# A change to a kernel

A Trainium2 kernel in raw Bass. Each change is traced through the code before it is run; then its result is given, and at the end why.

## The inputs

From the reference program:

~~~python
D_MODEL = 1024
BATCH = 1
SEQ = 512
DEPTH = 1
N_MEM = 256
Q_BLOCK = 128
RMS_EPS = 1e-6
NEG_INF = -1e30
ROPE_THETA = 10000.0
POS_OFFSET_MAX = 1024
DIFF_HEADS = 8
DIFF_HALF_DIM = 32
DIFF_V_DIM = 2 * DIFF_HALF_DIM
DIFF_QK_WIDTH = DIFF_HEADS * 2 * DIFF_HALF_DIM
DIFF_WIDTH = DIFF_HEADS * DIFF_V_DIM
MLA_HEADS = 8
MLA_Q_RANK = 256
MLA_KV_RANK = 128
MLA_NOPE_DIM = 64
MLA_ROPE_DIM = 32
MLA_QK_DIM = MLA_NOPE_DIM + MLA_ROPE_DIM
MLA_V_DIM = 64
MLA_WIDTH = MLA_HEADS * MLA_V_DIM
MIX_WIDTH = DIFF_WIDTH + MLA_WIDTH
IN_SPLITS = (DIFF_QK_WIDTH,
             2 * DIFF_QK_WIDTH,
             2 * DIFF_QK_WIDTH + DIFF_WIDTH,
             2 * DIFF_QK_WIDTH + DIFF_WIDTH + MLA_Q_RANK,
             2 * DIFF_QK_WIDTH + DIFF_WIDTH + MLA_Q_RANK + MLA_KV_RANK)
IN_PROJ_WIDTH = IN_SPLITS[-1] + MLA_ROPE_DIM
MEM_HEADS = 4
MEM_HEAD_DIM = 128
MEM_WIDTH = MEM_HEADS * MEM_HEAD_DIM
N_GROUPS = 4
EXPERTS_PER_GROUP = 8
N_EXPERTS = N_GROUPS * EXPERTS_PER_GROUP
def setup_inputs(seed=0):
    out = dict(first_inputs(seed))
    for name, value in second_inputs(seed + 1).items():
        if name != "x":
            out[name + "_2"] = value
    return out
def setup_inputs(seed=0):
    import zlib
    import numpy as np
    out = dict(_drawn_inputs(seed))
    spreads = {}
    factors = {'diff_lambda_q2': 3.245,
     'diff_lambda_k2': 7.009,
     'norm_cross_g': 8.0,
     'norm_mem_g': 5.101,
     'b_group_router': 5.846,
     'b_expert_router': 3.158,
     'ln_mix_2': 3.029,
     'ln_ffn_2': 2.937,
     'ln_mem_2': 8.0,
     'gdn_norm_2': 5.245,
     'swa_sinks_2': 35.524,
     'ln_kv_2': 8.0}
    for name, (base, spread) in spreads.items():
        noise = np.random.default_rng([zlib.crc32(name.encode()), seed]).standard_normal(out[name].shape)
        drawn = base * np.exp(spread * noise) if base else spread * noise
        out[name] = jnp.asarray(drawn.astype(out[name].dtype))
    for name, factor in factors.items():
        out[name] = (out[name] * factor).astype(out[name].dtype)
    return out
~~~

## The kernel

This version passes the check below. Parts that the changes do not touch are left out, as marked.

~~~python
import math
from collections import defaultdict
from contextlib import ExitStack
import concourse.bass as bass
import numpy as np
from concourse import mybir
F32 = mybir.dt.float32
F32R = mybir.dt.float32r
I32 = mybir.dt.int32
U32 = mybir.dt.uint32
ALU = mybir.AluOpType
ACT = mybir.ActivationFunctionType
AX_X = mybir.AxisListType.X
P = 128
S = 512
D = 1024
KT = D // P
QT = S // P
# ... lines 19 to 21 left out
DIFF_HEADS, DIFF_HALF, DIFF_V = 8, 32, 64
# ... lines 23 to 32 left out
GDN_HEADS, GDN_D = 6, 128
GDN_W = GDN_HEADS * GDN_D
CONV_K = 4
SWA_HEADS, SWA_KV, SWA_DH, SWA_ROT = 12, 2, 64, 16
D_FF = 2816
FF_TILES = D_FF // P
FF_PARTS = (8, 7, 7)
RING, SPLIT, BANKS = 6, 3, 2
CONST = {}
# ... lines 42 to 45 left out
    CONST[_n] = (_w, _k)
    _w += _k
CONST_W = _w
C_INV_MLA, C_SIGN_MLA, C_INV_SWA, C_SIGN_SWA, C_TOKEN, C_EPS = range(6)
# ... lines 50 to 69 left out
BASE = {}
# ... lines 71 to 76 left out
STAGE_OF = {_s[0]: _s for _s in STAGES}
TILE = [_s for _s in STAGES for _ in range(_s[1])]
class Events:
    def __init__(self, nc, ctx, plan):
        self.nc, self.ctx, self.plan = nc, ctx, plan
        self.sems, self.count, self.seen, self.waited = {}, {}, {}, {}
# ... lines 83 to 86 left out
    def done(self, ins, name, label=None, by=1):
        ins.then_inc(self.sem(name), by)
        self.count[name] = self.count.get(name, 0) + by
        if label is not None:
            self.seen[name, label] = self.count[name]
    def wait(self, eng, name, value):
        if self.waited.get((id(eng), name), 0) < value:
            eng.wait_ge(self.sem(name), value)
            self.waited[id(eng), name] = value
    def need(self, eng, name, label):
        self.wait(eng, name, self.plan[name, label])
    def step(self, eng, ins, name, label=None):
        self.done(ins, name, label)
        self.wait(eng, name, self.count[name])
MARKS = []
def program(nc, a, plan, stop=None):
    with ExitStack() as ctx:
        ev = Events(nc, ctx, plan)
        done, need, step = ev.done, ev.need, ev.step
        at = [16512]
        def place(name, shape, dt, where=None):
            size = int(np.prod(shape[1:])) * 4
            off = at[0] if where is None else where
            if where is None:
                at[0] += -(-size // 32) * 32
            return nc.alloc_sbuf_tensor_at(name, shape, dt, offset=off), off
        X, _ = place("x", [P, KT, S], F32)
        AR, ar_at = place("split_acts", [P, 32, S], F32R)
        AF, _ = place("split_acts_as_f32", [P, 32, S], F32, ar_at)
        WRAW, _ = place("w_raw", [P, RING, 1024], F32)
        WH, _ = place("w_high", [P, SPLIT, 1024], F32R)
        WL, _ = place("w_low", [P, SPLIT, 1024], F32R)
        H, _ = place("h", [P, 8, S], F32)
        SC, sc_at = place("scratch", [P, 2, S], F32)
        G, g_at = place("g", [P, 24, S], F32)
# ... lines 122 to 127 stand in the diff
        ps = [ctx.enter_context(nc.psum_tensor(f"ps{i}", [P, 512], F32)) for i in range(8)]
        ps_lin, ps_s, ps_t, ps_o, ps_m = ps[0:2], ps[2:4], ps[4:6], ps[6], ps[7]
        def const(name, rows=P):
            o, w = CONST[name]
            return CB[0:rows, o:o + w]
        def col(i, rows=slice(0, P)):
            o = CONST["cols"][0] + i
            return CB[rows, o:o + 1]
        def vec(name, i=0, n=1, rows=slice(0, P)):
            o = VEC[name][0] + i
            return VB[rows, o:o + n]
        ident = const("ident")
# ... lines 140 to 146 left out
        def wait_evac(eng, t):
            eng.wait_ge(evacuated[t % BANKS], t // BANKS + 1)
        def wait_stage_evac(eng, name, upto=None):
            last = BASE[name] + (STAGE_OF[name][1] if upto is None else upto) - 1
            for t in (last - 1, last):
                if t >= BASE[name]:
                    wait_evac(eng, t)
        def wait_products(eng, name):
            eng.wait_ge(tile_done, BASE[name] + STAGE_OF[name][1])
# ... lines 156 to 171 left out
            def __init__(self, name, high, low, ready, take_act=None, take_dve=None, before=None):
                self.name, self.high, self.low, self.ready = name, high, low, ready
                self.take_act, self.take_dve, self.before = take_act, take_dve, before
                _, self.nt, self.kt, self.m, self.n = STAGE_OF[name]
                self.base = BASE[name]
# ... lines 177 to 210 left out
            def __init__(self, t0):
                self.t0 = t0
# ... lines 213 to 226 left out
            return take
# ... lines 228 to 253 stand in the diff
                    if k == 0 and self.wait_dst:
                        self.wait_dst(act)
                    need(act, "norm_dve", (self.name, "h", k))
# ... lines 257 to 275 stand in the diff
                if self.high is not None:
                    self.lower(dve, self.kt - 1)
            def lower(self, dve, k):
                need(dve, "norm_act", (self.name, "high", k))
# ... lines 280 to 297 stand in the diff
            def tensor(self, pe):
# ... lines 299 to 309 left out
            def ready(self, k):
                return "split_dve", (self.name, k)
        class On:
            def __init__(self, tensor=None, scalar=None, vector=None, gpsimd=None, sync=None):
                nothing = lambda eng: None
                self.tensor, self.scalar, self.vector = tensor or nothing, scalar or nothing, vector or nothing
                self.gpsimd, self.sync = gpsimd or nothing, sync or nothing
        turns = {"n": 0}
        class Transposes:
            def __init__(self, name, groups, wait_first=None):
                self.name, self.groups, self.wait_first = name, groups, wait_first
                self.t0 = turns["n"]
                turns["n"] += len(groups)
# ... lines 323 to 349 left out
        class Attention:
            def __init__(self, name, heads, kind, scale, scores, width, probs, turned, pv, out, wait_scores, wait_v, wait_out=None, keys=None):
                self.name, self.heads, self.kind, self.scale = name, heads, kind, scale
                self.scores, self.width, self.probs, self.turned = scores, width, probs, turned
                self.pv, self.out, self.wait_scores, self.wait_v = pv, out, wait_scores, wait_v
                self.wait_out, self.keys = wait_out, keys
                self.maps = 2 if kind == "alibi" else 1
                self.m0, self.u0, self.h0 = att_m["n"], turns["n"], att_h["n"]
                att_m["n"] += heads * QT * self.maps
                turns["n"] += heads * QT
                att_h["n"] += heads
                self.units = [(h, i) for h in range(heads) for i in range(QT)]
# ... lines 362 to 382 left out
            def pe_turn(self, pe, n):
# ... lines 384 to 388 left out
                src = self.prob(n * self.maps)
                nb = self.width(i) // P
                for b in range(nb):
                    last = pe.transpose(ps_t[u % 2][:, b * P:(b + 1) * P], src[:, b * P:(b + 1) * P], ident)
                done(last, "turn_pe", u)
            def pe_values(self, pe, h):
# ... lines 395 to 400 stand in the diff
                rows, plan_ = self.pv(h)
                for lhs, (slot, src, q0, q1), first, lastk in plan_:
                    last = pe.matmul(ps_o[rows, q0:q1], lhs, self.turned[h % 2][:, slot, src:src + q1 - q0],
# ... lines 404 to 504 left out
        LAM = COL[:, 32:33]
        DIST_OFF = [P * (i * (i + 1) // 2) for i in range(QT + 1)]
        dist = AF[:, 20:23, :].rearrange("p k s -> p (k s)")
# ... lines 508 to 543 stand in the diff
            for n in names:
                ev.wait(eng, "ld_" + n, 16)
        lam_v = VEC["lam"][0]
        def early_vector(dve):
            load_waits(dve, "const", "vec", "pos", "posc")
            for i in range(2):
                step(dve, dve.tensor_tensor_reduce(out=SC[:, 0, 32 * i:32 * i + 32],
                                                   in0=vec("lam", 64 * i, 32), in1=vec("lam", 64 * i + 32, 32),
                                                   scale=1.0, scalar=0.0, op0=ALU.mult, op1=ALU.add,
# ... lines 553 to 574 left out
            def __init__(self, name, pos, inv, sign, cos, sin, wait):
                self.name, self.pos, self.inv, self.sign = name, pos, inv, sign
                self.cos, self.sin, self.wait = cos, sin, wait
# ... lines 578 to 605 left out
        class Rope:
            def __init__(self, name, tiles, rows, perm, cos, sin, waits):
                self.name, self.tiles, self.rows, self.perm = name, tiles, rows, perm
                self.cos, self.sin, self.waits = cos, sin, waits
            def tensor(self, pe):
# ... lines 611 to 616 stand in the diff
                    done(pe.matmul(ps_m[0:self.rows, :], self.perm[0:self.rows, 0:self.rows],
                                   self.tiles[k], start=True, stop=True), "rope_pe", (self.name, k))
            def scalar(self, act):
                pass
            def vector(self, dve):
                r = slice(0, self.rows)
                for k, x in enumerate(self.tiles):
                    need(dve, "rope_pe", (self.name, k))
                    s = SC[r, k % 2, :]
                    step(dve, dve.tensor_tensor(s, ps_m[r, :], self.sin[r, :], ALU.mult), "rope_dve",
                         (self.name, "swap", k))
                    step(dve, dve.tensor_tensor(x, x, self.cos[r, :], ALU.mult), "rope_dve")
                    step(dve, dve.tensor_tensor(x, x, s, ALU.add), "rope_dve", (self.name, k))
        hi = lambda k: AR[:, k, :]
        lo = lambda k: AR[:, 8 + k, :]
        x_tile = lambda k: X[:, k, :]
        h_tile = lambda k: H[:, k, :]
        fl = []
        cos_m, sin_m = g(20), g(21)
        fl.append(On(scalar=early_scalar, vector=early_vector))
        fl.append(Angles("mla", GI[:, 16, :], col(C_INV_MLA), col(C_SIGN_MLA), cos_m, sin_m,
                         lambda e: load_waits(e, "pos")))
        n_mix = Norm("mix", KT, S, x_tile, lambda k: vec("norm_mix", k), h_tile, hi, lo,
                     lambda e: load_waits(e, "x", "const", "vec"))
# ... lines 641 to 660 left out
        diff = Attention("diff", DIFF_HEADS, "alibi", DIFF_HALF ** -0.5, diff_scores, grow, probs4, turned4,
                         causal_pv(lambda h, j: G[:, 8 + j, h * 64:(h + 1) * 64]),
                         lambda h: H[out_rows(h), h // 2, :],
                         lambda e: wait_stage_evac(e, "in", 8), lambda e: None,
                         wait_out=lambda e: wait_products(e, "kpe"))
        fl.append(diff)
        last_head = lambda att: (lambda e: need(e, "att_act", ("out", att.h0 + att.heads - 1)))
# ... lines 668 to 681 left out
        fl.append(On(vector=kpe_tile))
# ... lines 683 to 697 left out
        fl.append(On(scalar=spread_kpe))
        mla = Attention("mla", MLA_HEADS, "causal", MLA_QK ** -0.5,
                        lambda h, i, r: (AF[0:96, 16 + h, i * P:(i + 1) * P], AF[0:96, 24 + h, 0:(i + 1) * P]),
                        grow, probs4, turned4, causal_pv(lambda h, j: G[:, 4 + j, h * 64:(h + 1) * 64]),
                        lambda h: H[out_rows(h), 4 + h // 2, :],
                        lambda e: (need(e, "mla_act", "keys"), need(e, "rope_dve", ("mla_q", MLA_HEADS - 1))),
                        lambda e: None)
        fl.append(mla)
# ... lines 706 to 719 stand in the diff
        mh = AR[:, 16:20, :].rearrange("p k (a s) -> p (k a) s", a=2)
        ml = AR[:, 20:24, :].rearrange("p k (a s) -> p (k a) s", a=2)
# ... lines 722 to 732 stand in the diff
        fl.append(Linear("memq", hi, lo, n_cross.ready, taker(lambda j: g(4 + j))))
# ... lines 734 to 737 left out
        cross = Attention("cross", MEM_HEADS, "full", MEM_DH1 ** -0.5,
# ... lines 739 to 742 left out
                          h_tile, lambda e: wait_stage_evac(e, "memq"), lambda e: None,
# ... lines 744 to 750 stand in the diff
        fl.append(n_ffn)
        GU32, _ = place("g_as_uint", [P, 24, S], U32, g_at)
        RW = G[:, 0, 0:KT * 36].rearrange("p (k c) -> p k c", c=36)
        LG = G[:, 1, 0:QT * 36].rearrange("p (t c) -> p t c", c=36)
# ... lines 755 to 759 left out
        BOTH = G[:, 2, 256:384].rearrange("p (t e) -> p t e", e=32)
# ... lines 761 to 769 left out
        BLK_E, N_BLK = GI[0:1, 19, 0:NBC], GI[0:1, 19, 48:49]
# ... lines 771 to 776 stand in the diff
                    last = pe.matmul(ps_m[:, i * 36:(i + 1) * 36], H[:, k, i * P:(i + 1) * P], RW[:, k, :],
                                     start=(k == 0), stop=(k == KT - 1))
            done(last, "route_pe", "logits")
# ... lines 780 to 784 left out
            for j in range(QT):
                last = pe.matmul(ps_m[:, 128:160], const("ones"), BOTH[:, j, :], start=(j == 0), stop=(j == QT - 1))
# ... lines 787 to 834 left out
            st(dve.tensor_tensor_scan(END, const("ones")[:, 0:32], NBF, 0.0, ALU.mult, ALU.add))
# ... lines 836 to 860 left out
        fl.append(On(tensor=router_tensor, scalar=router_scalar, vector=router_vector))
# ... lines 862 to 873 left out
        XB = G[:, 12:14, :].rearrange("p k s -> p (k s)")
        YB = G[:, 14:16, :]
        SG, HID = G[:, 16, 0:256], G[:, 16, 256:512]
        XH = AR[:, 0:2, :].rearrange("p k s -> p (k s)")
        XL = AR[:, 2:4, :].rearrange("p k s -> p (k s)")
        HH, HL = AR[:, 4, 0:256], AR[:, 5, 0:256]
# ... lines 880 to 931 left out
        def moe_tensor(pe):
# ... lines 933 to 937 left out
            with pe.Fori(0, cnt) as b:
                pe.wait_ge(x_low, 2 * b + 2)
                for p in range(4):
# ... lines 941 to 947 left out
                    last.then_inc(m_done, 1)
# ... lines 949 to 952 left out
                last.then_inc(h_turned, 1)
                pe.wait_ge(h_low, b + 1)
                for k in range(2):
                    pe.wait_ge(m_low, 6 * b + k + 11)
                    hs = slice(k * P, (k + 1) * P)
                    for n in range(2):
# ... lines 959 to 961 left out
                        last = pe.matmul(ps_y[n][:, :], HL[:, hs], whm(4 + k)[:, w], start=False, stop=(k == 1))
                    last.then_inc(m_done, 1)
        def moe_scalar(act):
            cnt = n_blocks(act)
            act.wait_ge(tile_done, MOE_AT)
            moe_high(act, 0, 0)
# ... lines 968 to 973 stand in the diff
                act.activation(SG, ps_gu[:, 0:256], ACT.Silu).then_inc(m_silu, 1)
                x_split_high(act, b + 1)
                act.wait_ge(h_turned, b + 1)
                act.activation(HH, ps_m[:, 0:256], ACT.Copy).then_inc(h_high, 1)
# ... lines 978 to 985 left out
        def moe_vector(dve):
# ... lines 987 to 991 left out
            with dve.Fori(0, cnt) as b:
# ... lines 993 to 998 left out
                dve.tensor_tensor(HL, ps_m[:, 0:256], HH.bitcast(F32), ALU.subtract).then_inc(h_low, 1)
# ... lines 1000 to 1048 left out
        YG = lambda i, q: G[:, 4 * (i % 2) + 2 * q:4 * (i % 2) + 2 * q + 2, :].rearrange("p k s -> p (k s)")
        fl.append(On(tensor=moe_tensor, scalar=moe_scalar, vector=moe_vector, gpsimd=moe_gpsimd))
        def combine_vector(dve):
            for i in range(QT):
                ev.wait(dve, f"ld_y{i}", 32)
# ... lines 1054 to 1062 left out
        def combine_tensor(pe):
            for i in range(QT):
                need(pe, "comb_dve", ("sum", i))
                for q in range(2):
                    if i:
                        need(pe, "comb_dve", ("x", i - 1, q))
                    for c in range(4):
                        k = 4 * q + c
                        last = pe.transpose(ps_s[q][:, c * P:(c + 1) * P], YG(i, 0)[:, k * P:(k + 1) * P], ident)
                    done(last, "comb_pe", (i, q))
        fl.append(On(tensor=combine_tensor, vector=combine_vector))
        moe_through = lambda e: need(e, "comb_dve", ("x", QT - 1, 1))
        cuts["moe"] = (len(fl), moe_through, MOE_AT)
# ... lines 1076 to 1081 stand in the diff
        ml2 = AR[:, 28:32, :].rearrange("p k (a s) -> p (k a) s", a=2)
# ... lines 1083 to 1089 stand in the diff
        fl += [n_mem2, Linear("mem2", lambda k: mh2[:, k, :], lambda k: ml2[:, k, :], n_mem2.ready,
                              taker(lambda j: (k2 if j % 4 < 2 else v2f)(j // 4)[:, j % 2, :]))]
# ... lines 1092 to 1096 left out
        n_mix0 = Norm("mix0", KT, S, x_tile, lambda k: vec("ln_mix0", k), h_tile, hi, lo, x_final1,
                      wait_dst=lambda e: (wait_products(e, "mem2"), need(e, *n_mem2.ready(KT - 1))))
# ... lines 1099 to 1102 left out
        def gdn_act(act, j, t, out):
# ... lines 1104 to 1110 left out
            elif j < N_CONV + GDN_HEADS:
                act.activation(AF[:, 16 + j - N_CONV, :], out, ACT.Silu).then_inc(evacuated[t % BANKS], 1)
            else:
                act.copy(AF[:, 22 + j - N_CONV - GDN_HEADS, :], out).then_inc(evacuated[t % BANKS], 1)
# ... lines 1115 to 1135 left out
        BETA, GC = G[0:GDN_HEADS, 18, :], G[0:GDN_HEADS, 19, :]
        fl.append(Linear("ba", hi, lo, None, taker(lambda j: G[0:GDN_HEADS, 18 + j, :])))
        def l2_scale(dve, k, s, label):
            if k < GDN_HEADS:
                done(dve.scalar_tensor_tensor(out=g(k), in0=g(k), scalar=GDN_D ** -0.5, in1=s, op0=ALU.mult,
# ... lines 1141 to 1147 stand in the diff
            r = slice(0, GDN_HEADS)
# ... lines 1149 to 1156 stand in the diff
            need(dve, "gate_act", "exp")
            st(ts(ab, ab, 1.0, None, ALU.add), "ab1")
            st(ts(GC, GC, 0.0, None, ALU.max))
# ... lines 1160 to 1164 left out
                st(dve.tensor_tensor_scan(sp_[:, cs], const("ones", GDN_HEADS), GC[:, cs], 0.0, ALU.mult, ALU.add))
            st(dve.tensor_copy(GC, sp_), "gc")
# ... lines 1167 to 1176 left out
        fl.append(On(scalar=gates_scalar, vector=gates_vector))
        gate_cols = Transposes("gate_cols", [
            ([(G[0:GDN_HEADS, 18 + q, c * P:(c + 1) * P], 24 * q + GDN_HEADS * c) for q in range(2)
              for c in range(QT)], (COL[:, 48:96], lambda b: b[:, 0:48]), None)],
            wait_first=lambda e: need(e, "gate_dve", "gc"))
# ... lines 1182 to 1195 left out
        k_rows = Transposes("k_rows", row_groups(6, KROW),
# ... lines 1197 to 1207 stand in the diff
            need(act, "turn_pe", k_rows.t0 - 1)
            for h in range(GDN_HEADS):
                need(act, "gcb_pe", h)
                done(act.copy(g(12 + h), ps_m[:, :]), "gcb_act", h)
            need(act, "cc_dve", "args")
            done(act.activation(CC[:, 0:24], COL[:, 72:96], ACT.Exp), "cc_act")
# ... lines 1214 to 1217 left out
        def cols_vector(dve):
            st = lambda ins, label=None: step(dve, ins, "cc_dve", label)
            need(dve, "gcb_act", GDN_HEADS - 1)
            need(dve, "turn_act", gate_cols.t0)
            need(dve, "gate_act", "ln")
# ... lines 1223 to 1228 stand in the diff
        fl.append(On(tensor=gcb_tensor, scalar=gcb_scalar, vector=cols_vector))
        k0_of = lambda l, h: k2(l)[64 * (h % 2):64 * (h % 2) + 64, h // 2, :]
# ... lines 1231 to 1243 left out
        LT, TT, RR, UU, INT = (heads_of(W4, q * GDN_W) for q in range(5))
# ... lines 1245 to 1407 left out
        fl.append(On(tensor=gdn_tensor, scalar=gdn_scalar, vector=gdn_vector, gpsimd=gdn_gpsimd))
        def gdn_gain(dve, k, s, label):
            step(dve, dve.scalar_tensor_tensor(out=h_tile(k), in0=h_tile(k), scalar=vec("gdn_norm"), in1=s,
# ... lines 1411 to 1424 stand in the diff
                ready = {}
                def take_act(act, j, t, out, name=name, width=width, p=p):
                    i, up = j // 2, j % 2
                    if not up:
                        act.wait_ge(tile_done, t + 1)
                        if i >= 2:
                            wait_evac(act, t - 3)
                        act.activation(H[:, i % 2, :], out, ACT.Silu).then_inc(evacuated[t % BANKS], 1)
                    else:
                        wait_evac(act, t)
                        if i == 0 and p:
                            wait_products(act, f"down{l}{p - 1}")
                        done(act.activation(AR[:, 16 + i, :], H[:, 2 + i % 2, :], ACT.Copy), "ff_act", (name, i))
                def take_dve(dve, j, t, out, name=name, width=width, p=p):
                    i, up = j // 2, j % 2
                    if up:
                        wait_evac(dve, t - 1)
                        dve.wait_ge(tile_done, t + 1)
                        dve.tensor_tensor(H[:, 2 + i % 2, :], H[:, i % 2, :], out,
                                          ALU.mult).then_inc(evacuated[t % BANKS], 1)
                        need(dve, "ff_act", (name, i))
                        done(dve.tensor_tensor(AR[:, 24 + i, :], H[:, 2 + i % 2, :],
# ... lines 1447 to 1457 stand in the diff
        fl += [n_kv, Linear("kv", hi, lo, n_kv.ready, taker(lambda j: g(j) if j < 2 else g(5)))]
        swa_v = Transposes("swa_v", [([(G[:, 5, i * P:(i + 1) * P], i * P) for i in range(QT)],
                                      (g(2), lambda b: b[:, :]), None)],
                           wait_first=lambda e: wait_stage_evac(e, "kv"))
        fl.append(swa_v)
        fl.append(Rope("swa_k", [g(0), g(1)], P, const("perm_swa"), cos_s, sin_s,
# ... lines 1464 to 1470 stand in the diff
                       lambda e: wait_stage_evac(e, "swaq")))
# ... lines 1472 to 1475 left out
        def swa_pv(h):
            plan_ = []
            for i in range(QT):
                tiles = [i] if i == 0 else [i - 1, i]
# ... lines 1480 to 1485 left out
        swa = Attention("swa", SWA_HEADS, "window", SWA_DH ** -0.5, swa_scores, lambda i: P if i == 0 else 2 * P,
                        probs_s, turned_s, swa_pv, lambda h: H[out_rows(h), h // 2, :],
                        lambda e: need(e, "rope_dve", ("swa_q", 5)), lambda e: need(e, "turn_act", swa_v.t0),
                        wait_out=lambda e: (wait_products(e, "swaq"), need(e, *n_mix1.ready(KT - 1))))
        att_mem1 = mem2_attention("mem1", 1, lambda h: G[out_rows(h), 11 + h // 2, :],
# ... lines 1491 to 1500 stand in the diff
            name, _, kt, m, _ = TILE[t]
            if t >= RING:
                sp.wait_ge(low_ready, t - RING + 1)
            sp.dma_start(WRAW[:, t % RING, 0:kt * m], a["w_" + name][t - BASE[name]]).then_inc(w_loaded[t % RING], 16)
        if stop:
            fl = fl[:cuts[stop][0]]
        last_tile = cuts[stop or "final"][2]
        block = ctx.enter_context(nc.Block())
        @block.sync
        def _(sp):
# ... lines 1511 to 1524 left out
            ev.wait(sp, "st_out", 16)
# ... lines 1526 to 1561 left out
def _blocks(n, width=P, at=0):
# ... lines 1563 to 1589 left out
    col = lambda v: v.reshape(-1, P).T
# ... lines 1591 to 1631 left out
    kv = _blocks(4, 64)
# ... lines 1633 to 1660 left out
~~~

## The check

Each version is built for the chip and then run in the instruction-level simulator with its race detector on. The run must end, and the outputs must be finite and agree with the reference within bounds. A version can fail by a data race, a semaphore race, a deadlock, NaN or inf, wrong values, a read of memory that it has not written, or a refusal by the build. The simulator fills memory that was never written with NaN and refuses most reads of bytes that still belong to an earlier tile.

## Change 1, to the kernel above

~~~diff
--- before.py
+++ after.py
@@ -122,6 +122,7 @@
         GI, _ = place("g_as_int", [P, 24, S], I32, g_at)
         CB, _ = place("consts", [P, CONST_W], F32)
         VB, _ = place("vectors", [P, VEC_W], F32)
+        ROOTS, _ = place("roots", [P, 64], F32)
         COL, col_at = place("columns", [P, 96], F32)
         COLI, _ = place("columns_as_int", [P, 96], I32, col_at)
         COLU, _ = place("columns_as_uint", [P, 96], U32, col_at)
@@ -228,26 +229,47 @@
         def add_to_x(dve, j, t, out):
             dve.wait_ge(tile_done, t + 1)
             dve.tensor_tensor(X[:, j, :], X[:, j, :], out, ALU.add).then_inc(evacuated[t % BANKS], 1)
-        shared = {"n": 0}
+        held = []
+        def claim(pe):
+            while held:
+                need(pe, *held.pop())
+        ones_col = const("ones")[:, 0:1]
         class Norm:
-            def __init__(self, name, kt, width, src, gain, dst, high, low, wait_src, wait_dst=None, scale=1.0 / D, ones=None, squares=24):
+            def __init__(self, name, kt, width, src, gain, dst, high, low, wait_src, wait_dst=None, scale=1.0 / D,
+                         early=False, roots_of=None):
                 self.name, self.kt, self.width, self.src = name, kt, width, src
                 self.gain, self.dst, self.high, self.low = gain, dst, high, low
-                self.wait_src, self.wait_dst, self.scale, self.ones = wait_src, wait_dst, scale, ones
-                self.squares = squares
-                self.ones = const("ones") if ones is None else ones
-                self.n = shared["n"]
-                shared["n"] += 1
-                self.sq = AF[:, squares:squares + 8, :].rearrange("p k s -> p (k s)")
+                self.wait_src, self.wait_dst, self.scale = wait_src, wait_dst, scale
+                self.early, self.roots_of = early, roots_of
+                self.sq = AF[:, 24:32, :].rearrange("p k s -> p (k s)")
+                self.total = H[:, 6, :] if early else self.sq
+                self.columns = width // P
+            def square(self, act, k):
+                if k >= 2:
+                    need(act, "norm_dve", (self.name, "part", k - 2))
+                dst = H[:, 6, :] if k == 0 else H[:, 4 + k % 2, :]
+                done(act.activation(dst, self.src(k), ACT.Square), "norm_act", (self.name, "sq", k))
+            def add_square(self, dve, k):
+                need(dve, "norm_act", (self.name, "sq", k))
+                if k:
+                    step(dve, dve.tensor_tensor(H[:, 6, :], H[:, 6, :], H[:, 4 + k % 2, :], ALU.add),
+                         "norm_dve", (self.name, "sum"))
+                    ev.seen["norm_dve", (self.name, "part", k)] = ev.seen["norm_dve", (self.name, "sum")]
+                else:
+                    ev.seen["norm_dve", (self.name, "part", 0)] = 0
             def scalar(self, act):
                 w = self.width
-                self.wait_src(act)
-                for k in range(self.kt):
-                    done(act.activation(self.sq[:, k * w:(k + 1) * w], self.src(k), ACT.Square),
-                         "norm_act", (self.name, "sq", k))
-                need(act, "norm_pe", (self.name, "sum"))
-                done(act.activation(SC[:, 0, 0:w], ps_m[:, 0:w], ACT.Sqrt, bias=col(C_EPS), scale=self.scale),
-                     "norm_act", (self.name, "root"))
+                if not self.roots_of:
+                    ev.wait(act, "ld_const", 16)
+                    act.activation(ROOTS[:, 63:64], col(C_EPS), ACT.Sqrt)
+                    if not self.early:
+                        self.wait_src(act)
+                        for k in range(self.kt):
+                            done(act.activation(self.sq[:, k * w:(k + 1) * w], self.src(k), ACT.Square),
+                                 "norm_act", (self.name, "sq", k))
+                    need(act, "norm_pe", (self.name, "sum"))
+                    done(act.activation(ROOTS[:, 0:self.columns], ps_m[:, 0:self.columns], ACT.Sqrt,
+                                        bias=col(C_EPS), scale=self.scale), "norm_act", (self.name, "root"))
                 if self.high is None:
                     return
                 for k in range(self.kt):
@@ -257,19 +279,25 @@
                     done(act.activation(self.high(k), self.dst(k), ACT.Copy), "norm_act", (self.name, "high", k))
             def vector(self, dve):
                 w = self.width
-                for k in range(self.kt):
-                    need(dve, "norm_act", (self.name, "sq", k))
-                    if k:
-                        step(dve, dve.tensor_tensor(self.sq[:, 0:w], self.sq[:, 0:w],
-                                                    self.sq[:, k * w:(k + 1) * w], ALU.add),
-                             "norm_dve", (self.name, "sum"))
-                need(dve, "norm_act", (self.name, "root"))
-                step(dve, dve.reciprocal(SC[:, 0, 0:w], SC[:, 0, 0:w]), "norm_dve", (self.name, "rstd"))
+                if self.early:
+                    self.add_square(dve, self.kt - 1)
+                elif not self.roots_of:
+                    for k in range(self.kt):
+                        need(dve, "norm_act", (self.name, "sq", k))
+                        if k:
+                            step(dve, dve.tensor_tensor(self.sq[:, 0:w], self.sq[:, 0:w],
+                                                        self.sq[:, k * w:(k + 1) * w], ALU.add),
+                                 "norm_dve", (self.name, "sum"))
+                if not self.roots_of:
+                    need(dve, "norm_act", (self.name, "root"))
+                    rs = ROOTS[:, 0:self.columns]
+                    step(dve, dve.reciprocal(rs, rs), "norm_dve", (self.name, "rstd"))
+                need(dve, "norm_pe", (self.name, "spread"))
                 for k in range(self.kt):
                     if k == 0 and self.wait_dst:
                         self.wait_dst(dve)
                     done(dve.scalar_tensor_tensor(out=self.dst(k), in0=self.src(k), scalar=self.gain(k),
-                                                  in1=SC[:, 0, 0:w], op0=ALU.mult, op1=ALU.mult),
+                                                  in1=ps_m[:, 0:w], op0=ALU.mult, op1=ALU.mult),
                          "norm_dve", (self.name, "h", k))
                     if self.high is not None and k:
                         self.lower(dve, k - 1)
@@ -280,18 +308,33 @@
                 done(dve.tensor_tensor(self.low(k), self.dst(k), self.high(k).bitcast(F32), ALU.subtract),
                      "norm_dve", (self.name, "low", k))
             def tensor(self, pe):
-                w = self.width
-                if self.kt > 1:
-                    need(pe, "norm_dve", (self.name, "sum"))
-                else:
-                    need(pe, "norm_act", (self.name, "sq", 0))
-                if (self.name, "free") in ps_m_free:
-                    need(pe, *ps_m_free[self.name, "free"])
-                done(pe.matmul(ps_m[:, 0:w], self.ones, self.sq[:, 0:w], start=True, stop=True),
-                     "norm_pe", (self.name, "sum"))
+                claim(pe)
+                if not self.roots_of:
+                    if self.kt > 1:
+                        need(pe, "norm_dve", (self.name, "sum"))
+                    else:
+                        need(pe, "norm_act", (self.name, "sq", 0))
+                    for i in range(self.columns):
+                        last = pe.matmul(ps_m[:, i:i + 1], self.total[:, i * P:(i + 1) * P], ones_col,
+                                         start=True, stop=True)
+                    done(last, "norm_pe", (self.name, "sum"))
+                    need(pe, "norm_dve", (self.name, "rstd"))
+                for i in range(self.columns):
+                    last = pe.matmul(ps_m[:, i * P:(i + 1) * P], ROOTS[:, i:i + 1].to_broadcast([P, P]), ident,
+                                     start=True, stop=True)
+                done(last, "norm_pe", (self.name, "spread"))
+                held.append(("norm_dve", (self.name, "h", self.kt - 1)))
             def ready(self, k):
                 return "norm_dve", (self.name, "low", k)
-        ps_m_free = {}
+        def add_and_square(norm):
+            def take_act(act, j, t, out):
+                wait_evac(act, t)
+                norm.square(act, j)
+            def take_dve(dve, j, t, out):
+                add_to_x(dve, j, t, out)
+                if j:
+                    norm.add_square(dve, j - 1)
+            return take_act, take_dve
         class Split:
             def __init__(self, name, kt, src, high, low, waits):
                 self.name, self.kt, self.src, self.high, self.low, self.waits = name, kt, src, high, low, waits
@@ -395,6 +438,7 @@
                 g = self.h0 + h
                 if h == 0:
                     self.wait_v(pe)
+                    claim(pe)
                 need(pe, "turn_act", self.u0 + h * QT + QT - 1)
                 if g:
                     need(pe, "att_act", ("out", g - 1))
@@ -508,36 +552,53 @@
         def minus_dist(i):
             return dist[:, DIST_OFF[i]:DIST_OFF[i + 1]]
         class HeadNorm:
-            def __init__(self, name, tiles, src, ones, scale, finish, wait_src):
-                self.name, self.tiles, self.src, self.ones = name, tiles, src, ones
+            def __init__(self, name, tiles, src, parts, scale, finish, wait_src):
+                self.name, self.tiles, self.src, self.parts = name, tiles, src, parts
                 self.scale, self.finish, self.wait_src = scale, finish, wait_src
+                o = CONST["blk64"][0]
+                self.members = ones_col if parts == 1 else CB[:, o:o + P:P // 2]
+                self.bank = lambda k: (ps_m, ps_o)[k % 2]
             def tensor(self, pe):
+                n = self.parts
+                claim(pe)
                 for k in range(self.tiles):
                     need(pe, "hn_act", (self.name, "sq", k))
-                    if k:
-                        need(pe, "hn_act", (self.name, "root", k - 1))
-                    elif (self.name, "free") in ps_m_free:
-                        need(pe, *ps_m_free[self.name, "free"])
-                    done(pe.matmul(ps_m[:, :], self.ones, SC[:, k % 2, :], start=True, stop=True),
-                         "hn_pe", (self.name, k))
+                    for i in range(QT):
+                        c = (k * QT + i) * n
+                        last = pe.matmul(ps_m[:, c:c + n], SC[:, k % 2, i * P:(i + 1) * P], self.members,
+                                         start=True, stop=True)
+                    done(last, "hn_pe", (self.name, "sum", k))
+                need(pe, "hn_dve", (self.name, "rstd"))
+                for k in range(self.tiles):
+                    if k >= 2:
+                        need(pe, "hn_dve", (self.name, k - 2))
+                    for i in range(QT):
+                        for r in range(n):
+                            c, w = 4 + (k * QT + i) * n + r, P // n
+                            last = pe.matmul(self.bank(k)[r * w:(r + 1) * w, i * P:(i + 1) * P],
+                                             ROOTS[:, c:c + 1].to_broadcast([P, w]), ident,
+                                             start=True, stop=True)
+                    done(last, "hn_pe", (self.name, "spread", k))
+                held.append(("hn_dve", (self.name, self.tiles - 1)))
             def scalar(self, act):
+                act.activation(ROOTS[:, 63:64], col(C_EPS), ACT.Sqrt)
                 self.wait_src(act)
-                for k in range(self.tiles + 1):
-                    if k < self.tiles:
-                        if k >= 2:
-                            need(act, "hn_dve", (self.name, k - 2))
-                        done(act.activation(SC[:, k % 2, :], self.src(k), ACT.Square), "hn_act",
-                             (self.name, "sq", k))
-                    if k:
-                        need(act, "hn_pe", (self.name, k - 1))
-                        done(act.activation(SC[:, (k - 1) % 2, :], ps_m[:, :], ACT.Sqrt, bias=col(C_EPS),
-                                            scale=self.scale), "hn_act", (self.name, "root", k - 1))
+                for k in range(self.tiles):
+                    if k >= 2:
+                        need(act, "hn_pe", (self.name, "sum", k - 2))
+                    done(act.activation(SC[:, k % 2, :], self.src(k), ACT.Square), "hn_act",
+                         (self.name, "sq", k))
+                need(act, "hn_pe", (self.name, "sum", self.tiles - 1))
+                n = self.tiles * QT * self.parts
+                done(act.activation(ROOTS[:, 4:4 + n], ps_m[:, 0:n], ACT.Sqrt, bias=col(C_EPS),
+                                    scale=self.scale), "hn_act", (self.name, "root"))
             def vector(self, dve):
+                n = self.tiles * QT * self.parts
+                need(dve, "hn_act", (self.name, "root"))
+                step(dve, dve.reciprocal(ROOTS[:, 4:4 + n], ROOTS[:, 4:4 + n]), "hn_dve", (self.name, "rstd"))
                 for k in range(self.tiles):
-                    need(dve, "hn_act", (self.name, "root", k))
-                    s = SC[:, k % 2, :]
-                    step(dve, dve.reciprocal(s, s), "hn_dve")
-                    self.finish(dve, k, s, (self.name, k))
+                    need(dve, "hn_pe", (self.name, "spread", k))
+                    self.finish(dve, k, self.bank(k)[:, :], (self.name, k))
         def g(k, n=None):
             return G[:, k, :] if n is None else G[:, k:k + n, :]
         def load_waits(eng, *names):
@@ -611,6 +672,7 @@
                 for k in range(len(self.tiles)):
                     if k == 0:
                         self.waits(pe)
+                        claim(pe)
                     need_n = ("rope_dve", (self.name, "swap", k - 1))
                     if k:
                         need(pe, *need_n)
@@ -706,14 +768,17 @@
         def diff_gain(dve, k, s, label):
             done(dve.scalar_tensor_tensor(out=h_tile(k), in0=h_tile(k), scalar=COL[:, 33:34], in1=s,
                                           op0=ALU.mult, op1=ALU.mult), "hn_dve", label)
-        fl.append(HeadNorm("diff", 4, h_tile, const("blk64"), 1.0 / DIFF_V, diff_gain, last_head(diff)))
+        fl.append(HeadNorm("diff", 4, h_tile, 2, 1.0 / DIFF_V, diff_gain, last_head(diff)))
         s_diff = Split("diff", 4, h_tile, hi, lo, lambda e: need(e, "hn_dve", ("diff", 3)))
         n_mo = Norm("mla_out", 4, S, lambda k: h_tile(4 + k), lambda k: vec("mla_out", k),
                     lambda k: h_tile(4 + k), lambda k: hi(4 + k), lambda k: lo(4 + k), last_head(mla),
                     scale=1.0 / S)
         fl += [s_diff, n_mo]
+        n_cross = Norm("cross", KT, S, x_tile, lambda k: vec("norm_cross", k), h_tile, hi, lo,
+                       lambda e: wait_stage_evac(e, "out"),
+                       wait_dst=lambda e: (wait_products(e, "out")), early=True)
         fl.append(Linear("out", hi, lo, lambda k: s_diff.ready(k) if k < 4 else n_mo.ready(k - 4),
-                         None, add_to_x))
+                         *add_and_square(n_cross)))
         cuts = {"mix": (len(fl), lambda e: wait_stage_evac(e, "out"), BASE["memkv"])}
         memv = lambda k0: G[:, k0:k0 + 4, :].rearrange("p k (a s) -> p (k a) s", a=2)
         raw1 = memv(20)
@@ -722,11 +787,8 @@
         n_mem = Norm("mem", KT, NMEM, lambda k: raw1[:, k, :], lambda k: vec("norm_mem", k),
                      lambda k: raw1[:, k, :], lambda k: mh[:, k, :], lambda k: ml[:, k, :],
                      lambda e: (load_waits(e, "mem"), last_head(mla)(e)))
-        n_mem.sq = H[:, 0:4, :].rearrange("p k s -> p (k s)")
+        n_mem.sq = n_mem.total = H[:, 0:4, :].rearrange("p k s -> p (k s)")
         n_mem.wait_src = lambda e: (load_waits(e, "mem"), need(e, *n_mo.ready(3)), need(e, *s_diff.ready(3)))
-        n_cross = Norm("cross", KT, S, x_tile, lambda k: vec("norm_cross", k), h_tile, hi, lo,
-                       lambda e: wait_stage_evac(e, "out"),
-                       wait_dst=lambda e: (wait_products(e, "out")))
         mk = memv(8)
         fl += [n_mem, Linear("memkv", lambda k: mh[:, k, :], lambda k: ml[:, k, :], n_mem.ready,
                              taker(lambda j: mk[:, j, :])), n_cross]
@@ -744,7 +806,9 @@
                           wait_out=lambda e: (wait_products(e, "memkv"), wait_products(e, "memq")))
         fl.append(cross)
         s_cross = Split("cross", 4, h_tile, hi, lo, last_head(cross))
-        fl += [s_cross, Linear("memo", hi, lo, s_cross.ready, None, add_to_x)]
+        n_ffn = Norm("ffn", KT, S, x_tile, lambda k: vec("norm_ffn", k), h_tile, None, None,
+                     lambda e: wait_stage_evac(e, "memo"), early=True)
+        fl += [s_cross, Linear("memo", hi, lo, s_cross.ready, *add_and_square(n_ffn))]
         cuts["cross"] = (len(fl), lambda e: wait_stage_evac(e, "memo"), MOE_AT)
         n_ffn = Norm("ffn", KT, S, x_tile, lambda k: vec("norm_ffn", k), h_tile, None, None,
                      lambda e: wait_stage_evac(e, "memo"))
@@ -771,6 +835,7 @@
         iota = const("iota")
         def router_tensor(pe):
             ev.wait(pe, "ld_router", 16)
+            claim(pe)
             for i in range(QT):
                 for k in range(KT):
                     need(pe, "norm_dve", ("ffn", "h", k))
@@ -968,6 +1033,7 @@
             moe_high(act, 0, 1)
             x_split_high(act, 0)
             with act.Fori(0, cnt) as b:
+                act.activation(ROOTS[:, 63:64], col(C_EPS), ACT.Silu)
                 for p in range(2, 6):
                     moe_high(act, b, p)
                 act.wait_ge(m_done, 6 * b + 7)
@@ -1076,6 +1142,9 @@
         n_final1 = Norm("final1", KT, S, x_tile, lambda k: vec("norm_final", k), x_tile, None, None, moe_through)
         fl.append(n_final1)
         cuts["first"] = (len(fl), lambda e: need(e, "norm_dve", ("final1", "h", KT - 1)), MOE_AT)
+        def ff_norm(l, x_done):
+            return Norm(f"ffn{l}", KT, S, x_tile, lambda k: vec(f"ln_ffn{l}", k), h_tile, hi, lo, x_done,
+                        wait_dst=x_done, early=True)
         x_final1 = lambda e: need(e, "norm_dve", ("final1", "h", KT - 1))
         fl.append(Prime(MOE_AT))
         mh2 = AR[:, 24:28, :].rearrange("p k (a s) -> p (k a) s", a=2)
@@ -1083,7 +1152,7 @@
         n_mem2 = Norm("mem2", KT, NMEM, lambda k: raw1[:, k, :], lambda k: vec("ln_mem", k),
                       lambda k: raw1[:, k, :], lambda k: mh2[:, k, :], lambda k: ml2[:, k, :],
                       lambda e: (load_waits(e, "mem2"), moe_through(e)), wait_dst=x_final1)
-        n_mem2.sq = H[:, 0:4, :].rearrange("p k s -> p (k s)")
+        n_mem2.sq = n_mem2.total = H[:, 0:4, :].rearrange("p k s -> p (k s)")
         k2 = lambda l: G[:, 20 + l, :].rearrange("p (c m) -> p c m", c=2)
         v2f = lambda l: G[:, l, :].rearrange("p (c m) -> p c m", c=2)
         v2 = lambda l: G[:, 22 + l, :].rearrange("p (t f) -> p t f", t=2)
@@ -1141,7 +1210,7 @@
                                               op1=ALU.mult), "hn_dve", label)
             else:
                 done(dve.tensor_tensor(g(k), g(k), s, ALU.mult), "hn_dve", label)
-        fl.append(HeadNorm("qk", 2 * GDN_HEADS, g, const("ones"), 1.0, l2_scale,
+        fl.append(HeadNorm("qk", 2 * GDN_HEADS, g, 1, 1.0, l2_scale,
                            lambda e: need(e, "conv_act", 2 * GDN_HEADS - 1)))
         def gates_vector(dve):
             st = lambda ins, label=None: step(dve, ins, "gate_dve", label)
@@ -1149,8 +1218,7 @@
             ts = dve.tensor_scalar
             wait_stage_evac(dve, "ba")
             need(dve, "gate_act", "beta")
-            st(ts(BETA, BETA, 1.0, None, ALU.add))
-            st(dve.reciprocal(BETA, BETA), "beta")
+            st(ts(BETA, BETA, 1.0, None, ALU.add), "beta")
             sp_, ab = SC[r, 0, :], SC[r, 1, :]
             st(ts(GC, GC, vec("dt", rows=r), None, ALU.add))
             st(dve.scalar_tensor_tensor(out=ab, in0=GC, scalar=-1.0, in1=GC, op0=ALU.mult, op1=ALU.min), "ab")
@@ -1197,11 +1265,12 @@
                             wait_first=lambda e: need(e, "hn_dve", ("qk", 2 * GDN_HEADS - 1)))
         fl += [v_rows, k_rows]
         def gcb_tensor(pe):
+            claim(pe)
             for h in range(GDN_HEADS):
                 if h:
                     need(pe, "gcb_act", h - 1)
                 else:
-                    need(pe, "hn_act", ("qk", "root", 2 * GDN_HEADS - 1))
+                    need(pe, "gate_dve", "gc")
                 done(pe.matmul(ps_m[:, :], ident[0:GDN_HEADS, h:h + 1].to_broadcast([GDN_HEADS, P]), GC,
                                start=True, stop=True), "gcb_pe", h)
         def gcb_scalar(act):
@@ -1223,6 +1292,7 @@
             as_ch = lambda f: f.rearrange("p (c h) -> p c h", h=GDN_HEADS)
             st(dve.tensor_copy(as_ch(GLAST), gc_last))
             st(dve.tensor_tensor(KGC, GLAST, COL[:, 72:96], ALU.subtract), "args")
+            st(dve.reciprocal(COL[:, 48:72], COL[:, 48:72]))
             need(dve, "cc_act", "exp")
             st(dve.tensor_tensor(BG, BG, COL[:, 48:72], ALU.mult), "cols")
             st(dve.memset(flat(AF, 12, 2)[:, 0:GDN_W], 0.0), "state0")
@@ -1411,14 +1481,13 @@
                                                op0=ALU.mult, op1=ALU.mult), "hn_dve")
             done(dve.tensor_tensor(h_tile(k), h_tile(k), AF[:, 16 + k, :], ALU.mult), "hn_dve", label)
         gdn_out = lambda e: (need(e, "gdn_act", (QT - 1, "o", 1)), need(e, "gdn_dve", (QT - 1, "S")))
-        fl.append(HeadNorm("gdn", GDN_HEADS, h_tile, const("ones"), 1.0 / GDN_D, gdn_gain, gdn_out))
+        fl.append(HeadNorm("gdn", GDN_HEADS, h_tile, 1, 1.0 / GDN_D, gdn_gain, gdn_out))
         s_gdn = Split("gdn", 8, lambda k: h_tile(k) if k < 6 else AF[:, 16 + k, :], hi, lo,
                       lambda e: need(e, "hn_dve", ("gdn", GDN_HEADS - 1)))
-        fl += [s_gdn, Linear("out0", hi, lo, s_gdn.ready, None, add_to_x)]
+        n_ff0 = ff_norm(0, lambda e: wait_stage_evac(e, "out0"))
+        fl += [s_gdn, Linear("out0", hi, lo, s_gdn.ready, *add_and_square(n_ff0))]
         cuts["s1"] = (len(fl), lambda e: wait_stage_evac(e, "out0"), BASE["gu00"])
-        def swiglu(l, x_done):
-            n = Norm(f"ffn{l}", KT, S, x_tile, lambda k: vec(f"ln_ffn{l}", k), h_tile, hi, lo, x_done,
-                     wait_dst=x_done)
+        def swiglu(l, n, following):
             fl.append(n)
             for p, width in enumerate(FF_PARTS):
                 name = f"gu{l}{p}"
@@ -1447,11 +1516,14 @@
                                                AR[:, 16 + i, :].bitcast(F32), ALU.subtract), "ff_dve", (name, i))
                 fl.append(Linear(name, hi, lo, n.ready if p == 0 else None, take_act, take_dve))
                 fl.append(Linear(f"down{l}{p}", lambda k: AR[:, 16 + k, :], lambda k: AR[:, 24 + k, :],
-                                 (lambda name: lambda k: ("ff_dve", (name, k)))(name), None, add_to_x))
-            return lambda e: wait_stage_evac(e, f"down{l}{len(FF_PARTS) - 1}")
-        x_ff0 = swiglu(0, lambda e: wait_stage_evac(e, "out0"))
+                                 (lambda name: lambda k: ("ff_dve", (name, k)))(name),
+                                 *(add_and_square(following) if p == len(FF_PARTS) - 1 else (None, add_to_x))))
+        x_ff0, x_ff1 = (lambda e: wait_stage_evac(e, f"down0{len(FF_PARTS) - 1}"),
+                        lambda e: wait_stage_evac(e, f"down1{len(FF_PARTS) - 1}"))
+        n_kv = Norm("kv", KT, S, x_tile, lambda k: vec("ln_kv", k), h_tile, hi, lo, x_ff0, wait_dst=x_ff0,
+                    early=True)
+        swiglu(0, n_ff0, n_kv)
         cuts["s2"] = (len(fl), x_ff0, BASE["kv"])
-        n_kv = Norm("kv", KT, S, x_tile, lambda k: vec("ln_kv", k), h_tile, hi, lo, x_ff0, wait_dst=x_ff0)
         cos_s, sin_s = g(3), g(4)
         fl.append(Angles("swa", GI[:, 16, :], col(C_INV_SWA), col(C_SIGN_SWA), cos_s, sin_s,
                          lambda e: load_waits(e, "pos2")))
@@ -1464,7 +1536,7 @@
                        lambda e: wait_stage_evac(e, "kv")))
         n_mix1 = Norm("mix1", KT, S, x_tile, lambda k: vec("ln_mix1", k), h_tile, hi, lo, x_ff0,
                       wait_dst=lambda e: (wait_products(e, "kv"), need(e, "rope_dve", ("swa_k", 1)),
-                                          need(e, *n_kv.ready(KT - 1))))
+                                          need(e, *n_kv.ready(KT - 1))), roots_of=n_kv)
         fl += [n_mix1, Linear("swaq", hi, lo, n_mix1.ready, taker(lambda j: g(5 + j), lambda e: need(
             e, "turn_pe", swa_v.t0)))]
         fl.append(Rope("swa_q", [g(5 + k) for k in range(6)], P, const("perm_swa"), cos_s, sin_s,
@@ -1491,10 +1563,12 @@
                                   lambda h: H[out_rows(h), 6 + h // 2, :], probs_s, turned_s,
                                   lambda e: wait_stage_evac(e, "swaq"), None)
         s_swa = Split("swa", 8, h_tile, hi, lo, last_head(att_mem1))
-        fl += [swa, att_mem1, s_swa, Linear("out1", hi, lo, s_swa.ready, None, add_to_x)]
+        n_ff1 = ff_norm(1, lambda e: wait_stage_evac(e, "out1"))
+        fl += [swa, att_mem1, s_swa, Linear("out1", hi, lo, s_swa.ready, *add_and_square(n_ff1))]
         cuts["s4"] = (len(fl), lambda e: wait_stage_evac(e, "out1"), BASE["gu10"])
-        x_ff1 = swiglu(1, lambda e: wait_stage_evac(e, "out1"))
-        n_final = Norm("final", KT, S, x_tile, lambda k: vec("ln_final", k), x_tile, None, None, x_ff1)
+        n_final = Norm("final", KT, S, x_tile, lambda k: vec("ln_final", k), x_tile, None, None, x_ff1,
+                       early=True)
+        swiglu(1, n_ff1, n_final)
         fl.append(n_final)
         cuts["final"] = (len(fl), lambda e: need(e, "norm_dve", ("final", "h", KT - 1)), N_TILES)
         def load_tile(sp, t):
~~~

### Trace

1. Hunks in order.
 - A `ROOTS` buffer [P, 64] F32, 256 bytes per partition.
 - `Norm` rewritten: sums of squares become [P,1] columns in `ps_m`, root and reciprocal are taken in `ROOTS[:, 0:columns]`, and the PE spreads them back into `ps_m`. It gains `early`, `roots_of`, `held`/`claim` and `add_and_square` (which uses H slots 4, 5, 6).
 - `Attention`, `Rope`, router and gcb call `claim(pe)`.
 - `HeadNorm` uses `ROOTS[:, 4:4+n]` and alternates banks `ps_m`, `ps_o`.
 - diff, cross, memo, out0, down02, out1 and down12 are paired with early norms.
 - An added Silu in the MoE loop, written to `ROOTS[:, 63:64]`.
 - BETA's reciprocal moves to `COL[:, 48:72]`.
 - `n_mix1` takes `roots_of=n_kv`.
 - `swiglu` is given its norms from outside.

2. `ROOTS` indices. For qk, n = 12*4*1 = 48, so columns 4..51. For diff, n = 4*4*2 = 32, so 4..35. For gdn, n = 24. Norm uses at most 0..3, and 63 is the throwaway column. No overlap, and each column is written by the root activation before the reciprocal and the spread.

3. PSUM in `Norm`. Do the spread matmuls overwrite sums that ACT still reads? Sums go to `ps_m[:, i:i+1]`; ACT's root waits on `(name,"sum")`; DVE's reciprocal waits on `root`; the PE waits on `rstd` before spreading. Closed. The last reader of the spread is DVE's `h`, pushed on `held` for the next `claim`. All of these matmuls use `start=True` and none accumulates, so the clearing of bits over the bank, as the Trainium skill's PSUM page states it, loses no partial sum.

4. `HeadNorm` banks. `self.bank(k)` for odd k is `ps_o`. For the diff `HeadNorm`, the earlier reader of `ps_o` is attention's ACT output. The PE needs `sq`, whose increment is on an ACT compute instruction issued after that output. Tile k = 2 waits for `hn_dve (name, 0)` before `ps_m` is rewritten; k = 0 follows `rstd`, after the root has read all sums. Output partitions 0 or 64 for two parts are column positions the Trainium skill's TensorE page allows.

5. Early squares, taken on cross during `out`. At j = 0 ACT waits for tile 0's evacuation and writes H[6]. At j = 1 it writes H[5], and at j = 2 H[4] after `part 0`, whose value is 0. At j = 3 it writes H[5] again after `part 1`, which is DVE's sum of square 1. At j = 7 it writes H[5] after `part 5`. DVE at j adds square j-1, and `vector` of the norm adds square 7. Is H[4..6] still being read by Split or `n_mo`? Tile 0 of `out` needs every `low` ready, including `n_mo.ready(3)`, and the evacuation follows that tile. Closed. `n_mem` then takes H[0:4], away from H[6].

6. `Events` labels. `done` sets `self.seen[name, label] = self.count[name]`, and `need` waits for `self.plan[name, label]`. One label therefore stands for one count; a second `done` under the same label replaces the first value. Does any label now occur twice? Each norm in the new scheme is meant to be one object whose squares are emitted at most once, either in the Linear (early) or in `scalar` (neither early nor `roots_of`). This must hold for every norm name.

7. The memo hunk. Added: `n_ffn = Norm("ffn", ..., early=True)`, then `Linear("memo", hi, lo, s_cross.ready, *add_and_square(n_ffn))`. After `cuts["cross"]` the unchanged lines remain: `n_ffn = Norm("ffn", KT, S, x_tile, ... lambda e: wait_stage_evac(e, "memo"))`, without `early`, followed by `fl.append(n_ffn)`. The Linear's closures hold the first object; the list holds the second. Both have `self.name == "ffn"`.
 For the other pairs (`n_cross`, `n_ff0`, `n_kv`, `n_ff1`, `n_final`) the old construction is deleted in the diff, so they have one object each.

8. Emission for ACT with this pair. In memo, `square(act, j)` emits `("ffn","sq",0)` to `("ffn","sq",7)`. Let the count of `norm_act` before them be c; the labels get c+1 to c+8. Then the second object's `scalar`, being neither early nor `roots_of`, runs `self.wait_src(act)` and emits the same labels again. Labels end at c+9 to c+16, since the activation in column 63 has no `done`. The plan's value for `("ffn","sq",0)` is hence c+9.

9. DVE in memo. `take_dve` at j = 0 performs `add_to_x`. At j = 1 it performs `add_to_x` on tile 1, then `norm.add_square(dve, 0)`, whose first line is `need(dve, "norm_act", ("ffn", "sq", 0))`: a wait for c+9. Could `waited` skip it? Only if DVE had already waited for that much, but earlier norms' labels lie at or below c. The wait is emitted.

10. ACT at that moment. At j = 0 it waits for tile 0's evacuation and squares: c+1. At j = 1 it waits for tile 1's evacuation, which DVE gave before blocking, and squares: c+2. At j = 2, `need` on `part 0` is 0, but `wait_evac(act, t)` for tile 2 needs DVE's `add_to_x` at j = 2, which stands behind the blocked wait on DVE's in-order queue. The count stays at c+2. The next seven increments cannot arrive, and the second object's squares lie further behind `wait_stage_evac(e, "memo")`.

11. Can anything else raise `norm_act`? Only ACT's `Norm` code increments it, and ACT is itself stopped. So DVE waits for c+9, ACT waits for DVE's evacuation, and the loop is closed on every schedule. The second pass of `program` emits the same labels, so the plan is not corrected. The lines that build the plan are left out, but `need` reads one value per label, and the only printed assignment in `done` keeps the last.

12. Remaining places. `roots_of=n_kv`: `ROOTS[:, 0:4]` is not rewritten between kv and mix1, as only Rope, Transposes and a Linear lie between. BETA: `COL[:, 48:72]` is turned from BETA (24*0 + 6*c), and the reciprocal stands after `need(dve, "turn_act", gate_cols.t0)` and before `BG` uses it. The MoE Silu writes only column 63 on ACT, and nobody reads that column.

13. Weighing. Space, banks and early squares for the other norms hold. The duplicate `"ffn"` norm gives a certain circular wait in `memo`, before the router or any later stage. No earlier race, unwritten read or illegal operand was found. The forecast is a hang at the second tile of memo.

Verdict before the run: it deadlocks (chance of passing: 4 in 100).

### Result

The version deadlocked.

~~~text
DeadlockException: Deadlock detected!
simulate(): machine quiescent with 7 timeline(s) still parked — deadlock:
  Core 0: DVE waits for ACT, ACT waits for DVE.
  The program has branches, so an instruction said to be still to come may never run.
  Core 0: DVE is stuck at I-15025 (EventSemaphore, just before kernel.py:169): norm_act (Sem170) is 70 and must be >= 77. ACT I-11185 (Activation, kernel.py:251) would add 1, but ACT is stuck at it; 125 more instructions would add to it.
  Core 0: ACT is stuck at I-11185 (Activation, kernel.py:251): evacuated0 (Sem109) is 27 and must be >= 28. DVE I-15028 (TensorTensor, kernel.py:231) would add 1, but comes 2 instructions after I-15025, where DVE is stuck; 102 more instructions would add to it.
  Core 0: PL is stuck at I-750 (Memset, kernel.py:1076): route_dve (Sem141) is 0 and must be >= 128. DVE I-15091 (Memset, kernel.py:864) would add 1, but comes 41 instructions after I-15025, where DVE is stuck; 131 more instructions would add to it.
  Core 0: SP is stuck at I-187 (DMACopy, kernel.py:1592): turn_act (Sem139) is 94 and must be >= 96. ACT I-11237 (TensorCopy, kernel.py:389) would add 1, but comes 39 instructions after I-11185, where ACT is stuck; 107 more instructions would add to it.
  Core 0: PE is stuck at I-2949 (EventSemaphore, just before kernel.py:191): low_ready (Sem107) is 56 and must be >= 57. DVE I-15026 (TensorTensor, kernel.py:169) would add 1, but comes 1 instruction after I-15025, where DVE is stuck; 202 more instructions would add to it.
~~~

## Trying a fix

Steps 7 to 10 found it: DVE holds at `norm_act` 70 of 77, c = 68, and ACT at `evacuated0` 27 of 28. The later `n_ffn` must go, so that each `("ffn", "sq", k)` stands for one count.

A separate fault lies behind it, and step 12 missed it. With `roots_of=n_kv`, `n_mix1.tensor` has only `claim(pe)` before it spreads into `ps_m`. Rope `swa_k` has emptied `held` and adds nothing, so the spread can overwrite `ps_m` while DVE's last swap reads it. Before the change, the wait for `("mix1", "sum")` covered that read. `Rope.tensor` must leave its last swap on `held`, as the other users of the bank do.

~~~diff
--- before.py
+++ after.py
@@ -679,4 +679,5 @@
                     done(pe.matmul(ps_m[0:self.rows, :], self.perm[0:self.rows, 0:self.rows],
                                    self.tiles[k], start=True, stop=True), "rope_pe", (self.name, k))
+                held.append(("rope_dve", (self.name, "swap", len(self.tiles) - 1)))
             def scalar(self, act):
                 pass
@@ -811,6 +812,4 @@
         fl += [s_cross, Linear("memo", hi, lo, s_cross.ready, *add_and_square(n_ffn))]
         cuts["cross"] = (len(fl), lambda e: wait_stage_evac(e, "memo"), MOE_AT)
-        n_ffn = Norm("ffn", KT, S, x_tile, lambda k: vec("norm_ffn", k), h_tile, None, None,
-                     lambda e: wait_stage_evac(e, "memo"))
         fl.append(n_ffn)
         GU32, _ = place("g_as_uint", [P, 24, S], U32, g_at)
~~~

With one `n_ffn`, DVE at the second memo tile waits for c+1, which ACT has given, and the early object also emits the norm itself. The added `held` entry orders the mix1 spread after the last swap; that swap needs only the rope matmul ahead of it, so no circular wait arises. Everything after memo has not yet run with the change, and left-out users of `ps_m` may hide a further race. Chance of passing: 80 in 100.

The patched version passed the check.

The pass confirms that no circular wait is left in memo and that the rest of the kernel runs. It does not test the `held` line alone. The patch cures both faults and undoes nothing of the change.

"as the other users of the bank do" is false: only `Norm` and `HeadNorm` push; `gcb_tensor` does not, though ACT's copy reads `ps_m`. What orders the next write after that copy rests partly on left-out lines, and the run that passed reported no race there. The last swap needs more than "only the rope matmul": DVE's earlier steps precede it. The patched version was not run on a chip.

## Why change 1 failed

The rule for the hang is in `done`: `self.seen[name, label] = self.count[name]` keeps the last count of a label. Before the change each square of `"ffn"` was emitted once, in `scalar`, after all of memo's evacuations. By the code, engines with in-order queues and this semaphore cycle would hang a chip too (not run).

The rule for the second fault is that a new write to `ps_m` must be ordered after its last reader on another engine, by a wait of its own or through other waits; `claim` gives only the waits that were pushed on `held`.

The trace in hindsight. The forecast was right, by the true cause: steps 7 to 10. The result also bears out step 11's reading of the left-out plan.

Step 1 is false: "diff, cross, memo, out0, down02, out1 and down12 are paired with early norms". The six Linears are out, memo, out0, down02, out1 and down12.

Step 13's "Space, banks and early squares for the other norms hold" is false for banks: the spread of `n_mix1` is not ordered after DVE's last read of `ps_m` in Rope `swa_k`. Step 12 looked only at `ROOTS` there. The deadlock came first, so no run showed that race; it rests on the code.

Step 4's earlier users of `ps_o` rest partly on left-out lines.

To carry over. When a change moves an object's construction earlier so that closures can capture it, check that the old construction is gone: here labels keyed by name kept the later count, and the earlier waiter waited for increments behind itself. When a change also drops a wait, check which reader of a shared bank that wait had covered.
